# Token-mixing block with cross-attention and a routed mixture of 32 experts

A Trainium2 kernel in raw Bass, and a series of changes to it. Each change is traced through the code, then its result is given.

The kernel runs four token mixers, cross-attention and a routed feed-forward over 256 tokens, with one hand-written program per engine in a single block. The sync queue streams weights into the rings `ring_a` and `ering`, whose slots are handed back by the counts `chunk_used` and `e_used`. In the expert stage the tensor engine runs `expert(e)` 32 times and then up to `OVB` overflow blocks: two first products go to banks 0 and 1, and the second product goes to later banks. The scalar and vector engines apply the activation, build `hT` and copy the result into `ysT`, signalling with `e_sg`, `e_h`, `e_ya` and `e_yd`. A closing stage transposes `ysT` through banks 4 to 7, ordered by `c_tp`, `c_act` and `c_dve`.

## The inputs

The reference program's inputs, by name, type and shape:

~~~text
x: float32 [1, 256, 2048]
mem: float32 [1, 256, 2048]
norm_mix: float32 [1, 2048]
norm_cross: float32 [1, 2048]
norm_ffn: float32 [1, 2048]
norm_final: float32 [2048]
norm_mem: float32 [2048]
w_in: float32 [1, 2048, 6672]
mlstm_conv: float32 [1, 3, 1024]
mlstm_gate_bias: float32 [1, 16]
hgrn_lower_bound: float32 [1, 512]
na_rpb: float32 [1, 8, 15, 31]
group_gain: float32 [1, 2048]
w_out: float32 [1, 2048, 2048]
xa_wq: float32 [1, 2048, 2048]
xa_wk: float32 [1, 2048, 2048]
xa_wv: float32 [1, 2048, 2048]
xa_wo: float32 [1, 2048, 2048]
moe_router_group: float32 [1, 2048, 4]
moe_router_expert: float32 [1, 2048, 32]
moe_w1: float32 [1, 32, 2048, 512]
moe_w3: float32 [1, 32, 2048, 512]
moe_w2: float32 [1, 32, 512, 2048]
~~~

## The kernel

This version passes the check below. Parts that the changes do not touch are left out, as marked.

~~~python
from contextlib import ExitStack
import numpy as np
import concourse.bass as bass
from concourse import mybir
ALU = mybir.AluOpType
ACT = mybir.ActivationFunctionType
AX = mybir.AxisListType
F32 = mybir.dt.float32
I32 = mybir.dt.int32
U32 = mybir.dt.uint32
U8 = mybir.dt.uint8
P = 128
D = 2048
KT = D // P
T = 256
NT = T // P
GW = 512
NH = 4
CH = 4
NCH = KT // CH
RING_A = 4
FF = 512
NE = 32
NG = 4
PG = NE // NG
ECH = 12
EB = 64
OVK = (T - EB) // EB
OVB = (2 * T) // (EB + 1)
SLOTS = 2 * T
EPS = 1e-6
GRID_W = 64
NA_H = 8
NA_D = 64
NA_KW = 16
RPB_R, RPB_C = 15, 31
XA_H = 4
XA_D = D // XA_H
NEG = -1.0e30
LOWEST = -3.0e38
W_IN = [
    ("mq", True, 0, 1.0), ("mk", True, 512, 1.0), ("mv", False, 1024, 1.0), ("mo", False, 1536, 1.0),
    ("hq", True, 2064, 1.0), ("hff", True, 2576, 1.0), ("hfb", True, 3088, 1.0), ("hi", False, 3600, 1.0),
    ("hg", False, 4112, 1.0), ("fu", True, 4624, 1.0), ("nq", True, 5136, NA_D ** -0.5), ("nk", True, 5648, 1.0),
    ("nv", False, 6160, 1.0),
]
G_COL = 2048
G_IN = len(W_IN)
G_WK, G_WV, G_WO, G_WQ, G_XO = G_IN, G_IN + 4, G_IN + 8, G_IN + 12, G_IN + 16
HG_LEVELS = 8
def constants():
# ... lines 52 to 56 left out
    tok = lambda m: m.reshape(NT, P, T).transpose(1, 0, 2).reshape(P, NT * T)
    dft = np.concatenate([np.cos(ang), np.sin(ang), tok(np.cos(angs) * norm), tok(-np.sin(angs) * norm)], 1)
    flip = np.eye(P)[::-1]
    fwd = np.where(c[:, None] <= c[None, :], 0.0, NEG)
    bwd = np.where(c[:, None] >= c[None, :], 0.0, NEG)
    selh = np.zeros((P, NH, P))
    for h in range(NH):
        selh[h, h] = 1.0
    col = np.arange(GRID_W)
    start = np.clip(col - NA_KW // 2, 0, GRID_W - NA_KW)
    ok = (col[None] >= start[:, None]) & (col[None] < start[:, None] + NA_KW)
    win = np.tile(np.where(ok, 0.0, NEG), (NT, 1))
    mix = np.concatenate([flip, fwd, bwd, selh.reshape(P, -1), win], 1)
    masks = np.zeros((P, 2, HG_LEVELS - 1, P), np.float32)
    for lev in range(HG_LEVELS - 1):
        h = 1 << lev
        same = (c[:, None] // (2 * h)) == (c[None, :] // (2 * h))
        odd = (c // h) % 2
        masks[:, 0, lev] = same & (odd[:, None] == 0) & (odd[None, :] == 1)
        masks[:, 1, lev] = same & (odd[:, None] == 1) & (odd[None, :] == 0)
    before = (c[:, None] < c[None, :]) * 1.0
    route = np.concatenate([before, np.ones((P, P)), np.tile(np.arange(SLOTS), (P, 1)), c[:, None] * 1.0], 1)
    return {"c_dft": dft.astype(np.float32), "c_mix": mix.astype(np.float32),
            "c_eye": np.eye(P, dtype=np.float32),
            "c_masks": masks.reshape(P, -1), "c_route": route.astype(np.float32)}
class Arena:
    def __init__(self, tensor):
        self.t = tensor
    def __call__(self, kib, *shape, parts=P):
        a = int(round(kib * 256))
        n = int(np.prod(shape))
        v = self.t[0:parts, a:a + n]
        if len(shape) == 2:
            v = v.rearrange("p (a b) -> p a b", b=shape[1])
        if len(shape) == 3:
            v = v.rearrange("p (a b c) -> p a b c", b=shape[1], c=shape[2])
        if len(shape) == 4:
            v = v.rearrange("p (a b c d) -> p a b c d", b=shape[1], c=shape[2], d=shape[3])
        return v
def flat(v):
    if len(v.shape) == 3:
        return v.rearrange("p a b -> p (a b)")
    return v.rearrange("p a b c -> p (a b c)")
def bc_mid(v, n):
    return v.unsqueeze(1).to_broadcast([v.shape[0], n, v.shape[1]])
def bc_last(v, n):
    return v.unsqueeze(2).to_broadcast([v.shape[0], v.shape[1], n])
def program(nc, ins, out, dbg=None):
    dbg = dbg or {}
    with ExitStack() as ctx:
        def sb(name, shape, dt=F32):
            return ctx.enter_context(nc.sbuf_tensor(name, shape, dt))
        def sem(name):
            return ctx.enter_context(nc.semaphore(name))
# ... lines 111 to 117 left out
        ps = ctx.enter_context(nc.psum_tensor("ps", [P, 8, 512], F32))
# ... lines 119 to 127 left out
        buf["q"], buf["k"] = arena(128, NH, T), arena(132, NH, T)
        buf["mv"] = arena(136, NT, NH, P + 1)
        o = 140.25
        for n in ("mo", "hq", "hff", "hfb", "hi", "hg", "fu", "nq", "nk", "nv"):
            a_form = n in ("mo", "hi", "hg", "nv")
            buf[n] = arena(o, NT, GW) if a_form else arena(o, NH, T)
            o += 4
        buf["mq"], buf["mk"] = arena(112, NH, T), arena(116, NH, T)
        decay_to = arena(180.25, NT, NH, T)
        hmask_f = arena(180.25, 2 * (HG_LEVELS - 1) * P)
        dft_c = arena(188.25, 2 * P)
        dft_t = arena(189.25, 2, NT, T)
        mixc = arena(193.25, 7 * P + GRID_W)
        flipm, tri = mixc[:, 0:P], [mixc[:, P:2 * P], mixc[:, 2 * P:3 * P]]
        selh = mixc[0:NH, 3 * P:7 * P].rearrange("p (h t) -> p h t", h=NH)
        win = mixc[:, 7 * P:]
        wg = arena(197, KT, 16)
        rows = arena(198, P)
        gt = arena(120, NH, T, parts=NH)
# ... lines 147 to 162 left out
        he = [arena(112, NH, T), arena(116, NH, T)]
        htmp = arena(120, NH, T)
        hone = arena(124, T)
        nbias = [arena(144.25, 2, T), arena(146.25, 2, T)]
        ns, npr, npt = arena(148.25, 2, T), arena(150.25, 2, T), arena(152.25, 2, NT, P)
        qT = arena(80, KT, T)
        oT = memT
        xp, xpt = arena(128, NT, T), arena(130, NT, T)
        xsT = arena(16, KT, SLOTS + EB)
        ysT = arena(52, KT, SLOTS + EB)
        xe = arena(88, KT, EB)
        selgT = arena(96, SLOTS // P, T)
        sg, hT = arena(100, FF // P, EB), arena(101, FF // P, EB)
        sel_r, sel_g, sel_t = arena(64, NT, SLOTS), arena(68, NT, SLOTS), arena(78, SLOTS)
        wr = arena(96, KT, 36)
        rt = arena(72, 1024)
        routec = arena(80, 2 * P + SLOTS + 1)
        before, ones, iota, iotap = (routec[:, 0:P], routec[:, P:2 * P], routec[:, 2 * P:2 * P + SLOTS],
                                     routec[:, 2 * P + SLOTS:])
        r_at = [0]
        def small(*shape):
            a = r_at[0]
            r_at[0] += int(np.prod(shape))
            assert r_at[0] <= 1024
            vv = rt[:, a:r_at[0]]
            return vv.rearrange("p (a b) -> p a b", b=shape[1]) if len(shape) == 2 else vv
# ... lines 189 to 201 left out
        def bank(b, *shape):
            w = int(np.prod(shape))
            vv = ps[:, b, 0:w]
            if len(shape) == 2:
                return vv.rearrange("p (a b) -> p a b", b=shape[1])
            if len(shape) == 3:
                return vv.rearrange("p (a b c) -> p a b c", b=shape[1], c=shape[2])
            return vv
        S = {}
# ... lines 211 to 228 left out
        def dense_chunk(g, i):
            if g < G_IN:
                w, c0 = ins["w_in"][0], W_IN[g][2]
            else:
                base = G_IN + 4 * ((g - G_IN) // 4)
                w, c0 = ins[w_src[base]][0], 512 * (g - base)
            return w[i * CH * P:(i + 1) * CH * P, c0:c0 + 512].rearrange("(c p) n -> p c n", p=P)
        def expert_chunk(e, i):
            w = (g1, g3, g2)[i // 4]
            w = w[e] if isinstance(e, int) else w[bass.ds(e, 1)].rearrange("a k n -> (a k) n")
            q = i % 4
            if i < 8:
                return w[q * CH * P:(q + 1) * CH * P, :].rearrange("(c p) n -> p c n", p=P)
            return w[:, q * 512:(q + 1) * 512].rearrange("(c p) n -> p c n", p=P)
        @block.sync
        def _(sp):
            sp.dma_start(ident[:], ins["c_eye"]).then_inc(S["eye_in"], 16)
            for n, name in enumerate(["norm_mix", "norm_cross", "norm_ffn", "norm_mem", "group_gain"]):
                src = ins[name] if name == "norm_mem" else ins[name][0]
                sp.dma_start(rows[n * KT:(n + 1) * KT, :], src.rearrange("(k p) -> k p", p=P)).then_inc(S["rows_in"], 16)
            sp.dma_start(rows[80:104, :], ins["mlstm_conv"][0].rearrange("t (c p) -> (t c) p", p=P)).then_inc(S["rows_in"], 16)
            sp.dma_start(h, ins["x"][0].rearrange("(j p) d -> p j d", p=P)).then_inc(S["x_in"], 16)
            sp.dma_start(mem, ins["mem"][0].rearrange("(j p) d -> p j d", p=P)).then_inc(S["mem_in"], 16)
            def load_dense(g):
                for i in range(NCH):
                    c = g * NCH + i
                    if c >= RING_A:
                        sp.wait_ge(S["chunk_used"], c - RING_A + 1)
                    sp.dma_start(ring_a[i], dense_chunk(g, i)).then_inc(s_ring[i], 16)
            for g in range(4):
                load_dense(g)
                if g == 0:
                    with nc.allow_non_contiguous_dma(reason="gate columns"):
                        sp.dma_start(wg, ins["w_in"][0][:, G_COL:G_COL + 16].rearrange("(c p) n -> p c n", p=P)).then_inc(S["wg_in"], 16)
                        sp.dma_start(gbias, ins["mlstm_gate_bias"][0].rearrange("(k h) -> h k", h=NH)).then_inc(S["gbias_in"], 16)
                    sp.dma_start(mixc, ins["c_mix"]).then_inc(S["cmix_in"], 16)
                    sp.dma_start(arena(188.25, 5 * 256), ins["c_dft"]).then_inc(S["cdft_in"], 16)
                    sp.dma_start(hmask_f, ins["c_masks"]).then_inc(S["cmask_in"], 16)
            for g in range(4, G_WO):
                load_dense(g)
            sp.wait_ge(S["y_done"], 4)
            for i in range(8):
                sp.dma_start(ering[i], expert_chunk(0, i)).then_inc(s_er[i], 16)
            for g in range(G_WO, G_XO + 4):
                load_dense(g)
            sp.wait_ge(S["xs_o"], XA_H)
            for i in range(8, ECH):
                sp.dma_start(ering[i], expert_chunk(0, i)).then_inc(s_er[i], 16)
            with nc.allow_non_contiguous_dma(reason="router columns"):
                sp.dma_start(wr[:, :, 0:NG], ins["moe_router_group"][0].rearrange("(c p) n -> p c n", p=P)).then_inc(S["wr_in"], 16)
                sp.dma_start(wr[:, :, NG:], ins["moe_router_expert"][0].rearrange("(c p) n -> p c n", p=P)).then_inc(S["wr_in"], 16)
            sp.dma_start(routec, ins["c_route"]).then_inc(S["route_in"], 16)
            with sp.Fori(1, NE) as e:
                for i in range(ECH):
                    sp.wait_ge(S["e_used"], e * ECH + (i + 1 - ECH))
                    sp.dma_start(ering[i], expert_chunk(e, i)).then_inc(s_er[i], 16)
            sp.wait_ge(S["tab_dve"], 2)
            nov = sp.value_load(table[0:1, 96:97], min_val=0, max_val=OVB)
            with sp.Fori(0, OVB) as b:
                with sp.If(b < nov):
                    e = sp.value_load(table[0:1, bass.ds(b + 32, 1)], min_val=0, max_val=NE - 1)
                    for i in range(ECH):
                        sp.wait_ge(S["e_used"], b * ECH + (NE * ECH + i + 1 - ECH))
                        sp.dma_start(ering[i], expert_chunk(e, i)).then_inc(s_er[i], 16)
            sp.wait_ge(S["c_tp"], 1)
            sp.dma_start(fgain, ins["norm_final"].rearrange("(a d) -> a d", a=1).to_broadcast([P, D])).then_inc(S["fgain_in"], 16)
            for j in range(NT):
                sp.wait_ge(S["fin_dve"], j + 1)
# ... lines 297 to 299 left out
        def _(pool):
# ... lines 301 to 312 left out
            for m in range(NA_H // 2 * NT):
                i, j = m // NT, m % NT
                if m == 0:
                    pool.wait_ge(S["h_pe"], 2 * HG_LEVELS + 1)
                    pool.wait_ge(S["h_mulk"], 2 * HG_LEVELS)
                    pool.wait_ge(S["h_mulq"], 2 * HG_LEVELS)
                if m >= 2:
                    pool.wait_ge(S["na_s"], m - 1)
# ... lines 321 to 331 left out
            def tokens_of(n, s):
                nc.gpsimd.tensor_copy(xe, xsT[:, :, bass.ds(s, EB)]).then_inc(S["e_x"], 1)
            s0 = pool.value_load(table[0:1, 0:1], min_val=0, max_val=SLOTS)
            tokens_of(0, s0)
            with pool.Fori(1, NE) as e:
                s = pool.value_load(table[0:1, bass.ds(e, 1)], min_val=0, max_val=SLOTS)
                pool.wait_ge(S["e_used"], e * ECH - 4)
                tokens_of(e, s)
            nov = pool.value_load(table[0:1, 96:97], min_val=0, max_val=OVB)
            with pool.Fori(0, OVB) as b:
                with pool.If(b < nov):
                    s = pool.value_load(table[0:1, bass.ds(b + 64, 1)], min_val=0, max_val=SLOTS)
                    pool.wait_ge(S["e_used"], b * ECH + (NE * ECH - 4))
                    tokens_of(b, s)
        @block.tensor
        def _(pe):
            mm = nc.tensor.matmul
            def turn(n, src, scales):
                for kk in range(KT // 2):
                    q = n * (KT // 2) + kk
                    if q >= 4:
                        pe.wait_ge(S["tp_act" if q % 2 == 0 else "tp_dve"], (q - 4) // 2 + 1)
                    o_ = bank(4 + kk % 4, 2, NT, P)
                    for u in range(2):
                        for j in range(NT):
                            k = 2 * kk + u
                            last = mm(o_[:, u, j, :], src[:, j, k * P:(k + 1) * P], scales[j], start=True, stop=True)
                    last.then_inc(S["tp_pe"], 1)
# ... lines 360 to 379 left out
            pe.wait_ge(S["rows_in"], 16 * 6)
            mm(ps[:, 0, 0:104], rows[0:104, :], ident[0:104, 0:104], start=True, stop=True).then_inc(S["cols_pe"], 1)
            pe.wait_ge(S["x_in"], 16)
            pe.wait_ge(S["diag_dve"], 1)
# ... lines 384 to 467 left out
            for s in range(2 * HG_LEVELS):
# ... lines 469 to 484 left out
                last.then_inc(S["h_pe"], 1)
            pe.wait_ge(S["h_cp"], 2 * HG_LEVELS + 1)
            for j in range(NT):
                for hd in range(NH):
# ... lines 489 to 535 left out
            def xa_scores(hd):
                if hd >= 1:
                    pe.wait_ge(S["xs_p"], 2 * hd)
                for j in range(NT):
                    for c in range(NH):
                        last = mm(bank(4, NT, T)[:, j, :], qT[:, 4 * hd + c, j * P:(j + 1) * P], kT[:, 4 * hd + c, :],
                                  start=(c == 0), stop=(c == NH - 1))
                last.then_inc(S["xs_pe"], 1)
# ... lines 544 to 582 left out
            mm(ps[0:1, 6, 0:P], eid, ident[:], start=True, stop=True)
            mm(ps[0:1, 6, P:2 * P], ost, ident[:], start=True, stop=True).then_inc(S["r_pe"], 1)
            pe.wait_ge(S["tab_dve"], 1)
            for k_ in range(KT):
# ... lines 587 to 599 left out
            def expert(n):
                pe.wait_ge(S["e_x"], n + 1)
                for half in range(2):
                    for i in range(4):
                        pe.wait_ge(s_er[4 * half + i], (n + 1) * 16)
                        for c in range(CH):
                            for f in range(FF // P):
                                first = i == 0 and c == 0 and f == 0
                                last = mm(bank(half, FF // P, EB)[:, f, :], ering[4 * half + i][:, c, f * P:(f + 1) * P],
                                          xe[:, i * CH + c, :], start=first, stop=(i == 3 and c == CH - 1), skip_group_check=True)
                        last.then_inc(S["e_used"], 1)
                pe.wait_ge(S["e_h"], n + 1)
                for i in range(4):
                    pe.wait_ge(s_er[8 + i], (n + 1) * 16)
                    if i == 0:
                        pe.wait_ge(S["e_ya"], n + 1)
                    if i == 2:
                        pe.wait_ge(S["e_yd"], n + 1)
                    for c in range(4):
                        for f in range(FF // P):
                            last = mm(bank(2 + i // 2, 8, EB)[:, (i % 2) * 4 + c, :], ering[8 + i][:, f, c * P:(c + 1) * P],
                                      hT[:, f, :], start=(f == 0), stop=(f == FF // P - 1))
                    last.then_inc(S["e_used"], 1)
            pe.wait_ge(S["sg_act"], 1)
            pe.wait_ge(S["proj_b"], G_XO + 4)
            with pe.Fori(0, NE) as e:
                expert(e)
            pe.wait_ge(S["tab_dve"], 2)
            nov = pe.value_load(table[0:1, 96:97], min_val=0, max_val=OVB)
            with pe.Fori(0, OVB) as b:
                with pe.If(b < nov):
                    expert(b + NE)
            nc.tensor.matmul(ps[:, 4, 0:P], ident[:], ident[:], start=True, stop=True).then_inc(S["c_tp"], 1)
            pe.wait_ge(S["c_act"], 1)
            pe.wait_ge(S["c_dve"], 1)
            n = 0
            for s in range(SLOTS // P):
                for kk in range(4):
                    if n >= 4:
                        pe.wait_ge(S["c_act" if n % 2 == 0 else "c_dve"], (n - 4) // 2 + 2)
                    for u in range(4):
                        k_ = 4 * kk + u
                        last = mm(ps[:, 4 + n % 4, u * P:(u + 1) * P], ysT[:, k_, s * P:(s + 1) * P], ident[:], start=True, stop=True)
                    last.then_inc(S["c_tp"], 1)
                    n += 1
            pe.wait_ge(S["c_act"], 9)
# ... lines 646 to 656 left out
        def _(act):
            fn = nc.scalar.activation
            steps, calls = [0], [0]
            def step(ins_):
                steps[0] += 1
                ins_.then_inc(S["act_step"], 1)
                act.wait_ge(S["act_step"], steps[0])
            def squares(src):
                step(fn(flat(ps[:, 0:4, :]), src[:, 0, :], ACT.Square, accum_out=st[:, 0:1]))
                fn(flat(ps[:, 0:4, :]), src[:, 1, :], ACT.Square, accum_out=st[:, 1:2]).then_inc(S["sq_act"], 1)
            def rsqrt(w):
                calls[0] += 1
                act.wait_ge(S["var_dve"], calls[0])
                step(fn(st[:, 16:16 + w], st[:, 8:8 + w], ACT.Ln))
                fn(st[:, 24:24 + w], st[:, 16:16 + w], ACT.Exp, scale=-0.5).then_inc(S["rs_act"], 1)
            def turned(n, dst, gain):
                for kk in range(0, KT // 2, 2):
                    act.wait_ge(S["tp_pe"], n * (KT // 2) + kk + 1)
                    for u in range(2):
                        k = 2 * kk + u
                        last = fn(dst[:, k, :], ps[:, 4 + kk % 4, u * T:(u + 1) * T], ACT.Copy, scale=cols[:, gain * KT + k:gain * KT + k + 1])
                    last.then_inc(S["tp_act"], 1)
            def dense_out(g, dst, scale=1.0):
                act.wait_ge(S["chunk_used"], NCH * (g + 1))
                fn(dst, ps[:, 2 * (g % 2), :] if len(dst.shape) == 2 else bank(2 * (g % 2), NH, P), ACT.Copy, scale=scale).then_inc(S["proj_a"], 1)
            act.wait_ge(S["cols_pe"], 1)
            fn(cols[:], ps[:, 0, 0:104], ACT.Copy).then_inc(S["cols_act"], 1)
            act.wait_ge(S["cols_act"], 1)
            act.wait_ge(S["x_in"], 16)
# ... lines 686 to 693 left out
            for g, (name, fm, _, scale) in enumerate(W_IN):
# ... lines 695 to 701 left out
                if g == 2:
                    act.wait_ge(S["conv_dve"], 1)
                    fn(flat(buf["q"]), flat(buf["q"]), ACT.Silu).then_inc(S["silu_act"], 1)
                    act.wait_ge(S["conv_dve"], 2)
                    fn(flat(buf["k"]), flat(buf["k"]), ACT.Silu).then_inc(S["silu_act"], 1)
                if g in (3, 4, 8):
                    b_ = buf[name]
                    act.wait_ge(S["proj_a"], g + 1)
                    act.wait_ge(S["proj_b"], g + 1)
                    fn(flat(b_), flat(b_), ACT.Sigmoid if g == 3 else ACT.Silu).then_inc(S["silu_act"], 1)
                if g == 5:
                    act.wait_ge(S["gate_dve"], 2)
# ... lines 714 to 719 left out
            for hd in range(NH):
# ... lines 721 to 732 left out
                for w in range(2):
                    act.wait_ge(S["ml_pv"], 2 * hd + w + 1)
                    fn(st[:, 44 + 2 * w:46 + 2 * w], bank(7 if w == 0 else 5, NT, P + 1)[:, :, P], ACT.Abs).then_inc(S["ml_den"], 1)
            rsqrt(NT)
            act.wait_ge(S["fn_pe"], 1)
            fn(fa[:, 0].rearrange("p g c n -> p (g c n)"), flat(ps[:, 4:6, :]), ACT.Copy).then_inc(S["fn_act"], 1)
            act.wait_ge(S["fn_pe"], 2)
            fn(y[:, 0, 2 * GW:3 * GW], ps[:, 4, :], ACT.Copy).then_inc(S["fn_act"], 1)
            rsqrt(NT)
            for w, name in enumerate(("hff", "hfb")):
# ... lines 743 to 759 left out
            act.wait_ge(S["h_o"], 1)
            fn(y[:, 0, GW:2 * GW], ps[:, 4, :], ACT.Copy).then_inc(S["h_oev"], 1)
            rsqrt(NT * NH)
            rsqrt(NT)
            for m in range(NA_H // 2 * NT):
# ... lines 765 to 768 left out
                for u in range(2):
                    fn(npr[:, u, :], ns[:, u, :], ACT.Exp, bias=st[:, 52 + u:53 + u], accum_out=st[:, 54 + u:55 + u]).then_inc(S["na_p"], 1)
                act.wait_ge(S["na_t"], m + 1)
                if m >= 1:
                    act.wait_ge(S["na_o"], m)
                fn(npt.rearrange("p u s t -> p (u s t)"), ps[:, 5, :], ACT.Copy).then_inc(S["na_tev"], 1)
                if m % 2 == 1:
                    g = G_WV + m // 2
# ... lines 777 to 787 left out
            for hd in range(XA_H):
# ... lines 789 to 791 left out
                for j in range(NT):
                    fn(xp[:, j, :], bank(4, NT, T)[:, j, :], ACT.Exp, bias=st[:, 52 + j:53 + j], scale=XA_D ** -0.5,
                       accum_out=st[:, 54 + j:55 + j]).then_inc(S["xs_p"], 1)
                act.wait_ge(S["xs_t"], hd + 1)
                if hd >= 1:
                    act.wait_ge(S["xs_o"], hd)
                fn(flat(xpt), ps[:, 5, :], ACT.Copy).then_inc(S["xs_tev"], 1)
                act.wait_ge(S["xs_o"], hd + 1)
                fn(flat(oT[:, 4 * hd:4 * hd + 2, :]), ps[:, 6, :], ACT.Copy).then_inc(S["xs_oa"], 1)
            act.wait_ge(S["proj_a"], G_XO + 4)
            act.wait_ge(S["proj_b"], G_XO + 4)
            squares(h)
            rsqrt(NT)
            turned(4, xT, 2)
            act.wait_ge(S["r_dve"], 1)
            for j in range(NT):
                step(fn(gexp, logit[:, j, 0:NG], ACT.Exp, bias=negm[:, j:j + 1], accum_out=gsum[:, j:j + 1]))
            act.wait_ge(S["r_dve"], 2)
            fn(vdif, vdif, ACT.Exp).then_inc(S["r_act"], 1)
            for k in range(0, KT, 2):
                act.wait_ge(S["g_pe"], k + 1)
                fn(xsT[:, k, 0:SLOTS], ps[:, 4 + k % 4, :], ACT.Copy, scale=cols[:, 2 * KT + k:2 * KT + k + 1]).then_inc(S["g_act"], 1)
            act.wait_ge(S["sg_pe"], 1)
            fn(flat(selgT), flat(ps[:, 4:6, :]), ACT.Copy).then_inc(S["sg_act"], 1)
            act.wait_ge(S["sg_act"], 1)
            act.wait_ge(S["tab_dve"], 2)
            fn(sg[:, 0, 0:1], selgT[:, 0, 0:1], ACT.Copy).then_inc(S["e_ya"], 1)
            def expert(n, s):
                act.wait_ge(S["e_used"], n * ECH + 4)
                fn(flat(sg), ps[:, 0, 0:FF // P * EB], ACT.Silu).then_inc(S["e_sg"], 1)
                act.wait_ge(S["e_used"], n * ECH + 10)
                act.wait_ge(S["e_ya"], n + 1)
                fn(ysT[:, 0:8, bass.ds(s, EB)], bank(2, 8, EB), ACT.Copy).then_inc(S["e_ya"], 1)
            act.wait_ge(S["e_ya"], 1)
            with act.Fori(0, NE) as e:
                s = act.value_load(table[0:1, bass.ds(e, 1)], min_val=0, max_val=SLOTS)
                expert(e, s)
            nov = act.value_load(table[0:1, 96:97], min_val=0, max_val=OVB)
            with act.Fori(0, OVB) as b:
                with act.If(b < nov):
                    s = act.value_load(table[0:1, bass.ds(b + 64, 1)], min_val=0, max_val=SLOTS)
                    expert(b + NE, s)
            act.wait_ge(S["c_tp"], 1)
            fn(sg[:, 0, 0:1], selgT[:, 0, 0:1], ACT.Copy).then_inc(S["c_act"], 1)
            n = 0
            for s in range(SLOTS // P):
                for kk in range(4):
                    if n % 2 == 0:
                        act.wait_ge(S["c_tp"], n + 2)
                        fn(ys[:, s, kk * 512:(kk + 1) * 512], ps[:, 4 + n % 4, :], ACT.Copy).then_inc(S["c_act"], 1)
                    n += 1
            act.wait_ge(S["c_add"], 8)
# ... lines 844 to 846 left out
        def _(dve):
            V = nc.vector
            steps, calls, norms = [0], [0], [0]
            def step(ins_):
                steps[0] += 1
                ins_.then_inc(S["dve_step"], 1)
                dve.wait_ge(S["dve_step"], steps[0])
            def rsqrt(w, inv):
                calls[0] += 1
                ss, var, r, t_ = st[:, 0:w], st[:, 8:8 + w], st[:, 24:24 + w], st[:, 32:32 + w]
                V.tensor_scalar(var, ss, inv, EPS, ALU.mult, ALU.add).then_inc(S["var_dve"], 1)
                dve.wait_ge(S["rs_act"], calls[0])
                step(V.tensor_tensor(t_, r, r, ALU.mult))
                step(V.tensor_tensor(t_, t_, var, ALU.mult))
                step(V.tensor_scalar(t_, t_, -0.5, 1.5, ALU.mult, ALU.add))
                step(V.tensor_tensor(r, r, t_, ALU.mult))
            def row_scale():
                norms[0] += 1
                dve.wait_ge(S["sq_act"], norms[0])
                rsqrt(NT, 1.0 / D)
                for j in range(NT):
                    last = V.tensor_scalar(diag[:, j, :], ident[:], st[:, 24 + j:25 + j], None, ALU.mult)
                last.then_inc(S["diag_dve"], 1)
            def turned(n, dst, gain):
                for kk in range(1, KT // 2, 2):
                    dve.wait_ge(S["tp_pe"], n * (KT // 2) + kk + 1)
                    for u in range(2):
                        k = 2 * kk + u
                        last = V.tensor_scalar(dst[:, k, :], ps[:, 4 + kk % 4, u * T:(u + 1) * T],
                                               cols[:, gain * KT + k:gain * KT + k + 1], None, ALU.mult)
                    last.then_inc(S["tp_dve"], 1)
            def dense_out(g, dst, scale=1.0):
                dve.wait_ge(S["chunk_used"], NCH * (g + 1))
                src = ps[:, 2 * (g % 2) + 1, :] if len(dst.shape) == 2 else bank(2 * (g % 2) + 1, NH, P)
                (V.tensor_copy(dst, src) if scale == 1.0 else V.tensor_scalar(dst, src, scale, None, ALU.mult)).then_inc(S["proj_b"], 1)
            def dense_add(g, n):
                dve.wait_ge(S["chunk_used"], NCH * (g + 1))
                for j in range(NT):
                    hv = h[:, j, GW * n:GW * (n + 1)]
                    V.tensor_tensor(hv, ps[:, 2 * (g % 2) + j, :], hv, ALU.add).then_inc(S["proj_a" if j == 0 else "proj_b"], 1)
            def group_norm(m):
                yv = y[:, :, GW * m:GW * (m + 1)]
                gtmp = arena(128, NT, GW)
                step(V.tensor_tensor(gtmp, yv, yv, ALU.mult))
                step(V.tensor_reduce(st[:, 0:NT], gtmp, AX.X, ALU.add))
                rsqrt(NT, 1.0 / GW)
                for j in range(NT):
                    last = V.tensor_scalar(yv[:, j, :], yv[:, j, :], st[:, 24 + j:25 + j], None, ALU.mult)
                last.then_inc(S["y_done"], 1)
# ... lines 896 to 901 left out
            turned(1, memT, 3)
            for g, (name, fm, _, scale) in enumerate(W_IN):
                if name == "mv":
                    dst = buf[name][:, 1, :, 0:P]
                elif fm:
                    dst = flat(buf[name][:, 2:4, :])
                else:
                    dst = buf[name][:, 1, :]
                dense_out(g, dst, scale)
                if g == 0:
                    dve.wait_ge(S["cmask_in"], 16)
                    step(V.tensor_copy(hmask.rearrange("p d l t -> p (d l t)"), hmask_f))
                if g == 1:
                    dve.wait_ge(S["proj_a"], 2)
                    dve.wait_ge(S["proj_b"], 2)
                    for n, (raw, dst) in enumerate((("mq", "q"), ("mk", "k"))):
                        tap = lambda t_, c: cols[:, 80 + 8 * t_ + 4 * n + c:81 + 8 * t_ + 4 * n + c]
                        for c in range(NH):
                            last = V.tensor_scalar(buf[dst][:, c, :], buf[raw][:, c, :], tap(1, c), None, ALU.mult)
                        step(last)
                        for c in range(NH):
# ... lines 923 to 1011 left out
            def halves(x, half):
                vv = flat(x).rearrange("p (b u t) -> p b u t", u=2, t=half)
                return vv[:, :, 0, :], vv[:, :, 1, :]
            def decay(s):
                w, half = s // HG_LEVELS, 1 << (s % HG_LEVELS)
                if s >= 2:
                    dve.wait_ge(S["h_mulk"], s - 1)
                    dve.wait_ge(S["h_mulq"], s - 1)
                (e0_, e1_), (b0_, b1_) = halves(he[s % 2], half), halves(hb[w], half)
                mid = (b0_[:, :, half - 1:half] if w == 0 else b1_[:, :, 0:1]).to_broadcast(list(b0_.shape))
                if w == 0:
                    V.tensor_tensor(e0_, mid, b0_, ALU.subtract)
                    V.tensor_tensor(e1_, b1_, mid, ALU.subtract).then_inc(S["h_sub"], 1)
                else:
                    V.tensor_tensor(e0_, b0_, mid, ALU.subtract)
                    V.tensor_tensor(e1_, mid, b1_, ALU.subtract).then_inc(S["h_sub"], 1)
            def queries(s):
                w, half = s // HG_LEVELS, 1 << (s % HG_LEVELS)
                dve.wait_ge(S["h_exp"], s + 1)
                if s >= 1:
                    dve.wait_ge(S["h_pe"], s)
                u = 1 if w == 0 else 0
                V.tensor_tensor(halves(hqk[s % 2], half)[u], halves(he[s % 2], half)[u], halves(buf["hq"], half)[u],
                                ALU.mult).then_inc(S["h_mulq"], 1)
            def scores(s):
                w, lev = s // HG_LEVELS, s % HG_LEVELS
                dve.wait_ge(S["h_pe"], s + 2)
                dve.wait_ge(S["h_cp"], s + 1)
                b0 = 6 - 2 * (s % 2)
                if lev == HG_LEVELS - 1:
                    o_ = decay_to[:, w, :, P:2 * P] if w == 0 else decay_to[:, w, :, 0:P]
                    V.tensor_copy(o_, bank(b0, NH, P)).then_inc(S["h_cp"], 1)
                else:
                    for u in range(NT):
                        last = V.copy_predicated(decay_to[:, u, :, u * P:(u + 1) * P], bc_mid(hmask[:, w, lev, :], NH), bank(b0 + u, NH, P))
                    last.then_inc(S["h_cp"], 1)
            dve.wait_ge(S["silu_act"], 4)
            decay(0)
            dve.wait_ge(S["h_pe"], 1)
            for u in range(NT):
                last = V.tensor_copy(decay_to[:, u, :, u * P:(u + 1) * P], bank(4 + u, NH, P))
            last.then_inc(S["h_cp"], 1)
            for s in range(2 * HG_LEVELS):
                if s + 1 < 2 * HG_LEVELS:
                    decay(s + 1)
                queries(s)
                if s >= 1:
                    scores(s - 1)
                if s >= 4 and s % 4 == 0:
                    g = G_WK + s // 4 - 1
                    dense_out(g, flat(kT[:, 4 * (g - G_WK) + 2:4 * (g - G_WK) + 4, :]))
            scores(2 * HG_LEVELS - 1)
            dense_out(G_WK + 3, flat(kT[:, 14:16, :]))
            dve.wait_ge(S["h_o"], 1)
# ... lines 1066 to 1073 left out
            for j in range(NT):
                yj = yh[:, j, :].rearrange("p (h d) -> p h d", h=NH)
                last = V.tensor_tensor(yj, yj, bc_last(st[:, 24 + NH * j:24 + NH * (j + 1)], P), ALU.mult)
            step(last)
            dve.wait_ge(S["silu_act"], 5)
            step(V.tensor_tensor(yh, yh, buf["hg"], ALU.mult))
            group_norm(1)
            for m in range(NA_H // 2 * NT):
                i, j = m // NT, m % NT
                dve.wait_ge(S["na_s"], m + 1)
                if m >= 1:
                    dve.wait_ge(S["na_p"], 2 * m)
                grid = lambda x: x.rearrange("p u (a w) -> p u a w", w=GRID_W)
                V.tensor_tensor(grid(ns), grid(ps[:, 4::3, 0:T]), win.unsqueeze(1).unsqueeze(1).to_broadcast([P, 2, 4, GRID_W]),
                                ALU.add).then_inc(S["na_m"], 1)
                dve.wait_ge(S["na_m"], m + 1)
                step(V.tensor_reduce(st[:, 52:54], ns, AX.X, ALU.max))
                V.tensor_scalar(st[:, 52:54], st[:, 52:54], -1.0, None, ALU.mult).then_inc(S["na_max"], 1)
                dve.wait_ge(S["na_p"], 2 * m + 2)
                V.reciprocal(st[:, 44:46], st[:, 54:56]).then_inc(S["na_r"], 1)
                dve.wait_ge(S["na_r"], m + 1)
                dve.wait_ge(S["na_o"], m + 1)
                for u in range(2):
                    c0 = 3 * GW + (2 * i + u) * NA_D
                    V.tensor_scalar(y[:, j, c0:c0 + NA_D], bank(6, 2, NA_D)[:, u, :], st[:, 44 + u:45 + u], None, ALU.mult).then_inc(S["na_y"], 1)
                if m % 2 == 1:
                    dense_out(G_WV + m // 2, v[:, 1, GW * (m // 2):GW * (m // 2 + 1)])
# ... lines 1101 to 1111 left out
            for hd in range(XA_H):
# ... lines 1113 to 1115 left out
                step(V.tensor_reduce(st[:, 52:54], bank(4, NT, T), AX.X, ALU.max))
                V.tensor_scalar(st[:, 52:54], st[:, 52:54], -(XA_D ** -0.5), None, ALU.mult).then_inc(S["xs_max"], 1)
                dve.wait_ge(S["xs_p"], 2 * hd + 2)
                step(V.reciprocal(st[:, 44:46], st[:, 54:56]))
                if hd >= 1:
                    dve.wait_ge(S["xs_t"], hd)
                for j in range(NT):
                    last = V.tensor_scalar(diag[:, j, :], ident[:], st[:, 44 + j:45 + j], None, ALU.mult)
                last.then_inc(S["xs_diag"], 1)
                dve.wait_ge(S["xs_o"], hd + 1)
                V.tensor_copy(flat(oT[:, 4 * hd + 2:4 * hd + 4, :]), ps[:, 7, :]).then_inc(S["xs_od"], 1)
            for n in range(4):
                dense_add(G_XO + n, n)
            row_scale()
            V.tensor_copy(st[:, 40:42], st[:, 24:26])
            turned(4, xT, 2)
            dve.wait_ge(S["r_pe"], 1)
            dve.wait_ge(S["route_in"], 16)
            V.memset(lgrp, LOWEST)
            step(V.tensor_copy(logit, bank(4, NT, 36)))
            step(V.tensor_copy(lgrp[:, :, 0:NG], logit[:, :, 0:NG]))
            for j in range(NT):
                last = V.max(gmax8[:, j, :], lgrp[:, j, :])
            step(last)
            for j in range(NT):
# ... lines 1141 to 1171 left out
            V.tensor_tensor(hits, hit[:, 0, :], hit[:, 1, :], ALU.add).then_inc(S["r_dve"], 1)
            dve.wait_ge(S["r_act"], 1)
            V.reciprocal(ggate, gsum)
            step(V.tensor_scalar(w0, vdif, 1.0, None, ALU.add))
# ... lines 1176 to 1202 left out
            step(V.scalar_tensor_tensor(ost, iotap, float(EB), ost, ALU.mult, ALU.add))
            V.tensor_scalar(ost, ost, float(SLOTS), None, ALU.min).then_inc(S["r_dve"], 1)
            for j in range(NT):
                rj = rank[:, j, :]
# ... lines 1207 to 1227 left out
            for k in range(1, KT, 2):
                dve.wait_ge(S["g_pe"], k + 1)
                V.tensor_scalar(xsT[:, k, 0:SLOTS], ps[:, 4 + k % 4, :], cols[:, 2 * KT + k:2 * KT + k + 1], None, ALU.mult).then_inc(S["g_dve"], 1)
            V.memset(xsT[:, :, SLOTS:], 0.0).then_inc(S["g_dve"], 1)
            dve.wait_ge(S["sg_act"], 1)
            V.tensor_copy(hT[:, 0, 0:1], ident[:, 0:1]).then_inc(S["e_yd"], 1)
            dve.wait_ge(S["tab_dve"], 2)
            def expert(n, s):
                dve.wait_ge(S["e_used"], n * ECH + 8)
                dve.wait_ge(S["e_sg"], n + 1)
                V.tensor_tensor(flat(hT), ps[:, 1, 0:FF // P * EB], flat(sg), ALU.mult).then_inc(S["e_h"], 1)
                dve.wait_ge(S["e_used"], n * ECH + 12)
                dve.wait_ge(S["e_yd"], n + 1)
                V.tensor_copy(ysT[:, 8:16, bass.ds(s, EB)], bank(3, 8, EB)).then_inc(S["e_yd"], 1)
            dve.wait_ge(S["e_yd"], 1)
            with dve.Fori(0, NE) as e:
                s = dve.value_load(table[0:1, bass.ds(e, 1)], min_val=0, max_val=SLOTS)
                expert(e, s)
            nov = dve.value_load(table[0:1, 96:97], min_val=0, max_val=OVB)
            with dve.Fori(0, OVB) as b:
                with dve.If(b < nov):
                    s = dve.value_load(table[0:1, bass.ds(b + 64, 1)], min_val=0, max_val=SLOTS)
                    expert(b + NE, s)
            dve.wait_ge(S["c_tp"], 1)
            V.tensor_copy(hT[:, 0, 0:1], ident[:, 0:1]).then_inc(S["c_dve"], 1)
            n = 0
            for s in range(SLOTS // P):
                for kk in range(4):
                    if n % 2 == 1:
                        dve.wait_ge(S["c_tp"], n + 2)
                        V.tensor_copy(ys[:, s, kk * 512:(kk + 1) * 512], ps[:, 4 + n % 4, :]).then_inc(S["c_dve"], 1)
                    n += 1
# ... lines 1260 to 1269 left out
            for j in range(NT):
                V.scalar_tensor_tensor(res[:, j, :], h[:, j, :], st[:, 24 + j:25 + j], fgain, ALU.mult, ALU.mult).then_inc(S["fin_dve"], 1)
INS = ["x", "mem", "norm_mix", "norm_cross", "norm_ffn", "norm_final", "norm_mem", "w_in", "mlstm_conv", "mlstm_gate_bias",
       "na_rpb", "group_gain", "w_out", "xa_wq", "xa_wk", "xa_wv", "xa_wo", "moe_router_group", "moe_router_expert",
       "moe_w1", "moe_w3", "moe_w2"]
def kernel(**inputs):
# ... lines 1276 to 1283 left out
    for name, a in given.items():
        a = _np.ascontiguousarray(a)
        arrays[f"in_{name}_dram"] = a
        aps[name] = nc.dram_tensor(f"in_{name}_dram", a.shape, _mybir.dt.from_np(a.dtype), kind="ExternalInput").ap()
    out = nc.dram_tensor("out_0_dram", (1, T, D), _mybir.dt.float32, kind="ExternalOutput").ap()
# ... lines 1289 to 1292 left out
~~~

## The check

Each version is built for the chip and then run in the instruction-level simulator with its race detector on. The run must end, and the outputs must be finite and agree with the reference within bounds. A version can fail by a data race (a PSUM bank conflict among them), a semaphore race, a deadlock, NaN or inf, wrong values, a read of memory that it has not written, or a refusal by the build. The simulator fills memory that was never written with NaN and refuses most reads of bytes that still belong to an earlier tile.

## Change 1, to the kernel above

This one passes the check and is taken as given; a later change starts from it.

~~~diff
--- before.py
+++ after.py
@@ -24,9 +24,9 @@
 NG = 4
 PG = NE // NG
 ECH = 12
-EB = 64
-OVK = (T - EB) // EB
-OVB = (2 * T) // (EB + 1)
+EB = 96
+OVK = -(-(T - EB) // EB)
+OVB = 2 * T // EB
 SLOTS = 2 * T
 EPS = 1e-6
 GRID_W = 64
@@ -169,12 +169,12 @@
         oT = memT
         xp, xpt = arena(128, NT, T), arena(130, NT, T)
         xsT = arena(16, KT, SLOTS + EB)
-        ysT = arena(52, KT, SLOTS + EB)
-        xe = arena(88, KT, EB)
-        selgT = arena(96, SLOTS // P, T)
-        sg, hT = arena(100, FF // P, EB), arena(101, FF // P, EB)
+        ysT = arena(54, KT, SLOTS + EB)
+        xe = arena(92, KT, EB)
+        selgT = arena(98, SLOTS // P, T)
+        sg, hT = sb("sg", [P, FF // P, EB]), sb("hT", [P, FF // P, EB])
         sel_r, sel_g, sel_t = arena(64, NT, SLOTS), arena(68, NT, SLOTS), arena(78, SLOTS)
-        wr = arena(96, KT, 36)
+        wr = arena(101, KT, 36)
         rt = arena(72, 1024)
         routec = arena(80, 2 * P + SLOTS + 1)
         before, ones, iota, iotap = (routec[:, 0:P], routec[:, P:2 * P], routec[:, 2 * P:2 * P + SLOTS],
@@ -617,7 +617,7 @@
                         pe.wait_ge(S["e_yd"], n + 1)
                     for c in range(4):
                         for f in range(FF // P):
-                            last = mm(bank(2 + i // 2, 8, EB)[:, (i % 2) * 4 + c, :], ering[8 + i][:, f, c * P:(c + 1) * P],
+                            last = mm(bank(2 + i, 4, EB)[:, c, :], ering[8 + i][:, f, c * P:(c + 1) * P],
                                       hT[:, f, :], start=(f == 0), stop=(f == FF // P - 1))
                     last.then_inc(S["e_used"], 1)
             pe.wait_ge(S["sg_act"], 1)
@@ -629,7 +629,7 @@
             with pe.Fori(0, OVB) as b:
                 with pe.If(b < nov):
                     expert(b + NE)
-            nc.tensor.matmul(ps[:, 4, 0:P], ident[:], ident[:], start=True, stop=True).then_inc(S["c_tp"], 1)
+            nc.tensor.matmul(ps[:, 6, 0:P], ident[:], ident[:], start=True, stop=True).then_inc(S["c_tp"], 1)
             pe.wait_ge(S["c_act"], 1)
             pe.wait_ge(S["c_dve"], 1)
             n = 0
@@ -818,10 +818,12 @@
             fn(sg[:, 0, 0:1], selgT[:, 0, 0:1], ACT.Copy).then_inc(S["e_ya"], 1)
             def expert(n, s):
                 act.wait_ge(S["e_used"], n * ECH + 4)
-                fn(flat(sg), ps[:, 0, 0:FF // P * EB], ACT.Silu).then_inc(S["e_sg"], 1)
-                act.wait_ge(S["e_used"], n * ECH + 10)
+                fn(flat(sg[:]), ps[:, 0, 0:FF // P * EB], ACT.Silu).then_inc(S["e_sg"], 1)
+                act.wait_ge(S["e_used"], n * ECH + 9)
                 act.wait_ge(S["e_ya"], n + 1)
-                fn(ysT[:, 0:8, bass.ds(s, EB)], bank(2, 8, EB), ACT.Copy).then_inc(S["e_ya"], 1)
+                fn(ysT[:, 0:4, bass.ds(s, EB)], bank(2, 4, EB), ACT.Copy)
+                act.wait_ge(S["e_used"], n * ECH + 11)
+                fn(ysT[:, 8:12, bass.ds(s, EB)], bank(4, 4, EB), ACT.Copy).then_inc(S["e_ya"], 1)
             act.wait_ge(S["e_ya"], 1)
             with act.Fori(0, NE) as e:
                 s = act.value_load(table[0:1, bass.ds(e, 1)], min_val=0, max_val=SLOTS)
@@ -1235,10 +1237,12 @@
             def expert(n, s):
                 dve.wait_ge(S["e_used"], n * ECH + 8)
                 dve.wait_ge(S["e_sg"], n + 1)
-                V.tensor_tensor(flat(hT), ps[:, 1, 0:FF // P * EB], flat(sg), ALU.mult).then_inc(S["e_h"], 1)
+                V.tensor_tensor(flat(hT[:]), ps[:, 1, 0:FF // P * EB], flat(sg[:]), ALU.mult).then_inc(S["e_h"], 1)
+                dve.wait_ge(S["e_used"], n * ECH + 10)
+                dve.wait_ge(S["e_yd"], n + 1)
+                V.tensor_copy(ysT[:, 4:8, bass.ds(s, EB)], bank(3, 4, EB))
                 dve.wait_ge(S["e_used"], n * ECH + 12)
-                dve.wait_ge(S["e_yd"], n + 1)
-                V.tensor_copy(ysT[:, 8:16, bass.ds(s, EB)], bank(3, 8, EB)).then_inc(S["e_yd"], 1)
+                V.tensor_copy(ysT[:, 12:16, bass.ds(s, EB)], bank(5, 4, EB)).then_inc(S["e_yd"], 1)
             dve.wait_ge(S["e_yd"], 1)
             with dve.Fori(0, NE) as e:
                 s = dve.value_load(table[0:1, bass.ds(e, 1)], min_val=0, max_val=SLOTS)
~~~

## Change 2, on top of change 1

~~~diff
--- before.py
+++ after.py
@@ -613,7 +613,7 @@
                     pe.wait_ge(s_er[8 + i], (n + 1) * 16)
                     if i == 0:
                         pe.wait_ge(S["e_ya"], n + 1)
-                    if i == 2:
+                    if i == 1:
                         pe.wait_ge(S["e_yd"], n + 1)
                     for c in range(4):
                         for f in range(FF // P):
@@ -629,7 +629,7 @@
             with pe.Fori(0, OVB) as b:
                 with pe.If(b < nov):
                     expert(b + NE)
-            nc.tensor.matmul(ps[:, 6, 0:P], ident[:], ident[:], start=True, stop=True).then_inc(S["c_tp"], 1)
+            nc.tensor.matmul(ps[:, 4, 0:P], ident[:], ident[:], start=True, stop=True).then_inc(S["c_tp"], 1)
             pe.wait_ge(S["c_act"], 1)
             pe.wait_ge(S["c_dve"], 1)
             n = 0
~~~

The tensor engine's `e_yd` wait moves from `i == 2` to `i == 1`, and the single matmul that first increments `c_tp` writes bank 4 instead of bank 6. Two things are to be checked: whether the last expert's scalar-engine read of bank 4 is ordered before that matmul, and whether the `e_yd` wait covers the reuse of both bank 3 and bank 5.

In the version it starts from, `bank(2 + i, 4, EB)` makes `i == 2` fill bank 4. The scalar engine reads it with `fn(ysT[:, 8:12, bass.ds(s, EB)], bank(4, 4, EB), ACT.Copy).then_inc(S["e_ya"], 1)` after `e_used` reaches `n * ECH + 11`. The tensor engine waits on such reads at `i == 0`, with `e_ya` at `n + 1`: one dummy increment plus n experts, so expert n waits for expert n - 1.

After the last expert no wait covers that read. The tensor engine finishes `i == 3`, finds `tab_dve` already at 2, and writes bank 4, while the scalar copy of 384 columns is free to be running. `pe.wait_ge(S["c_act"], 1)` stands after that matmul. The Trainium skill's PSUM page says the hardware does not arbitrate two engines on one bank and quadrant.

The dummy copy and each bank 5 copy raise `e_yd`, and each bank 3 copy stands ahead in the vector engine's in-order queue. A wait for `n + 1` at `i == 1` covers both banks. Bank 4 is left with a data race.

Verdict: it fails with a data race.

Result: the version failed with a data race.

~~~text
PsumBankConflict: PSUM bank conflict (core 0): PE WRITE(ps) and the earlier Activation READ(ps) both use PSUM bank 4, partitions 0-31, and nothing orders them: the earlier instruction is Activation instruction #309 and engine PE is only synchronized with Activation instructions through #307. Two engines may not access one 2048-byte PSUM bank within the same 32-partition quadrant at the same time, reads included and whether or not their bytes overlap (here partitions 0-127 on Activation and 0-127 on PE): the bank is one single-ported RAM per partition and the hardware does not arbitrate. On trn2 the NEFF runs to completion and NRT reports TRAINIUM_NC_ERROR_TYPE_PSUM_COLLISION (NRT_EXEC_COMPLETED_WITH_ERR, code 1004), a colliding read can return corrupted data and a colliding Activation or DVE write is mostly dropped; measured for every pairing of a PE write, an Activation read or write and a DVE read or write in one block, clean across quadrants and across banks. Order the two with a semaphore wait, or put them on different banks. (neuron-cc's scheduler fences such pairs, in a pass concourse does not run; Tile serializes the accesses to each PSUM bank.)
[cut]
~~~

## Change 3, to the kernel above

~~~diff
--- before.py
+++ after.py
@@ -1235,10 +1235,12 @@
             def expert(n, s):
                 dve.wait_ge(S["e_used"], n * ECH + 8)
                 dve.wait_ge(S["e_sg"], n + 1)
-                V.tensor_tensor(flat(hT), ps[:, 1, 0:FF // P * EB], flat(sg), ALU.mult).then_inc(S["e_h"], 1)
+                V.tensor_tensor(flat(hT[:]), ps[:, 1, 0:FF // P * EB], flat(sg[:]), ALU.mult).then_inc(S["e_h"], 1)
+                dve.wait_ge(S["e_used"], n * ECH + 10)
+                dve.wait_ge(S["e_yd"], n + 1)
+                V.tensor_copy(ysT[:, 4:8, bass.ds(s, EB)], bank(3, 4, EB))
                 dve.wait_ge(S["e_used"], n * ECH + 12)
-                dve.wait_ge(S["e_yd"], n + 1)
-                V.tensor_copy(ysT[:, 8:16, bass.ds(s, EB)], bank(3, 8, EB)).then_inc(S["e_yd"], 1)
+                V.tensor_copy(ysT[:, 12:16, bass.ds(s, EB)], bank(5, 4, EB)).then_inc(S["e_yd"], 1)
             dve.wait_ge(S["e_yd"], 1)
             with dve.Fori(0, NE) as e:
                 s = dve.value_load(table[0:1, bass.ds(e, 1)], min_val=0, max_val=SLOTS)
~~~

The vector engine's `expert` now makes two four-chunk copies, bank 3 to `ysT[:, 4:8]` and bank 5 to `ysT[:, 12:16]`, instead of one eight-chunk copy from bank 3. Two things are to be checked: whether banks 3 and 5 hold those chunks once `e_used` reaches the awaited counts, and whether the scalar and vector copies together write all sixteen chunks of `ysT` without conflict.

The tensor engine still uses `bank(2 + i // 2, 8, EB)`: `i` 0 and 1 fill bank 2, `i` 2 and 3 fill bank 3 with chunks 8 to 15. `e_used` gains eight in the first products and one per `i` afterwards, so `n * ECH + 10` is reached when `i == 1` ends. At that count the vector engine reads `bank(3, 4, EB)`. For expert 0 the tensor engine goes on to `i == 2`, finds `e_yd` at 1 from the dummy copy, and writes bank 3. Its other wait, on `s_er[8 + i]`, concerns weights. No semaphore joins this read and this write, so they race on bank 3.

No matmul in `expert` writes bank 5. The scalar engine still copies bank 2 to `ysT[:, 0:8, bass.ds(s, EB)]` at count 10, so chunks 4 to 7 have two unordered writers, chunks 8 to 11 have none, and chunks 12 to 15 get old data. Those faults come later: the vector copy fetches bank 3 before it stores into `ysT`, and the chunks are read in the closing transposes.

Verdict: it fails with a data race.

Result: the version failed with a data race.

~~~text
PsumBankConflict: PSUM bank conflict (core 0): DVE READ(ps) and the earlier PE WRITE(ps) both use PSUM bank 3, partitions 0-31, and nothing orders them: the earlier instruction is PE instruction #2392 and engine DVE is only synchronized with PE instructions through #2391. Two engines may not access one 2048-byte PSUM bank within the same 32-partition quadrant at the same time, reads included and whether or not their bytes overlap (here partitions 0-127 on PE and 0-127 on DVE): the bank is one single-ported RAM per partition and the hardware does not arbitrate. On trn2 the NEFF runs to completion and NRT reports TRAINIUM_NC_ERROR_TYPE_PSUM_COLLISION (NRT_EXEC_COMPLETED_WITH_ERR, code 1004), a colliding read can return corrupted data and a colliding Activation or DVE write is mostly dropped; measured for every pairing of a PE write, an Activation read or write and a DVE read or write in one block, clean across quadrants and across banks. Order the two with a semaphore wait, or put them on different banks. (neuron-cc's scheduler fences such pairs, in a pass concourse does not run; Tile serializes the accesses to each PSUM bank.)
[cut]
~~~

## Change 4, to the kernel above

~~~diff
--- before.py
+++ after.py
@@ -629,7 +629,7 @@
             with pe.Fori(0, OVB) as b:
                 with pe.If(b < nov):
                     expert(b + NE)
-            nc.tensor.matmul(ps[:, 4, 0:P], ident[:], ident[:], start=True, stop=True).then_inc(S["c_tp"], 1)
+            nc.tensor.matmul(ps[:, 6, 0:P], ident[:], ident[:], start=True, stop=True).then_inc(S["c_tp"], 1)
             pe.wait_ge(S["c_act"], 1)
             pe.wait_ge(S["c_dve"], 1)
             n = 0
~~~

The single matmul that follows the expert loops and first increments `c_tp` writes bank 6 instead of bank 4. Two things are to be checked: whether every earlier read of bank 6, including the `xsT` gather copies, is ordered before this matmul, and whether the later transposes through banks 4 to 7 remain ordered by `c_act` and `c_dve` after all earlier reads of those banks.

The scalar engine's gather copies read `ps[:, 4 + k % 4, :]` for even `k`, hence banks 4 and 6, the last of bank 6 at `k` = 14. The copy into `selgT` that raises `sg_act` and the dummy that first raises `e_ya` stand behind them, and the Trainium skill's PSUM page calls the ScalarE and VectorE queues strict FIFO. The tensor engine waits for `sg_act` and `e_ya` before the second product, and for `e_h`, which the vector engine raises behind everything ahead of its own `expert`. The expert loops use banks 0 to 3 only, so every read of bank 6 is ordered before the matmul.

The transposes first wait for `c_act` and `c_dve` at 1. Each is raised behind its engine's expert loop, once `c_tp` is 1, so all earlier reads of banks 4 to 7 are covered. From `n` = 4, `(n - 4) // 2 + 2` waits for the copy of `n - 4` from the same bank. Readers wait for `c_tp` at `n + 2`: the single matmul plus `n + 1` transposes. The transpose at `n` = 2 overwrites bank 6 from the same engine, and nothing reads the single matmul's product.

Verdict: it passes the check.

Result: the version passed the check.
